# Moving the low-half subtraction of the FFN activations from the vector engine to GpSimd, interleaved with the adaLN weight loads on that queue

A Trainium2 kernel in raw Bass, reviewed for correctness before it was run.

## The reference

~~~python
import math
import jax, jax.numpy as jnp
from jax import lax
import numpy as np
D_MODEL = 2048
BATCH = 1
SEQ = 256
DEPTH = 2
GRID_W = 64
CTX_LEN = 256
N_MIXERS = 2
N_ATTN = (DEPTH + N_MIXERS - 1) // N_MIXERS
N_CONV = DEPTH // N_MIXERS
DIFF_HEADS = 8
HEAD_DIM = 128
V_HEAD_DIM = 2 * HEAD_DIM
QK_WIDTH = DIFF_HEADS * 2 * HEAD_DIM
V_WIDTH = DIFF_HEADS * V_HEAD_DIM
QKV_WIDTH = 2 * QK_WIDTH + V_WIDTH
ROPE_THETA = 10000.0
Q_BLOCK = 128
CONV_W = 3
D_FF = 5632
N_MOD = 6
EPS = 1e-6
kernel_name = "hybrid_diffattn_shortconv_dit_trunk"
def rmsnorm(x, gain=None):
    xf = x.astype(jnp.float32)
    y = (xf * lax.rsqrt(jnp.mean(xf * xf, axis=-1, keepdims=True) + EPS)).astype(x.dtype)
    return y if gain is None else y * gain
def adaln(cond, w_ada, b_ada):
    mod = jax.nn.silu(cond) @ w_ada + b_ada
    return jnp.split(mod, N_MOD, axis=-1)
def modulate(h, shift, scale):
    return h * (1.0 + scale) + shift
def dwconv3(x, w):
    xp = jnp.pad(x, ((0, 0), (1, 1), (0, 0)))
    return xp[:, :-2] * w[0] + xp[:, 1:-1] * w[1] + xp[:, 2:] * w[2]
def axial_rope_tables(n_tokens):
    rows = n_tokens // GRID_W
    row = jnp.repeat(jnp.arange(rows, dtype=jnp.float32), GRID_W)
    col = jnp.tile(jnp.arange(GRID_W, dtype=jnp.float32), rows)
    half = HEAD_DIM // 2
    inv_freq = 1.0 / (ROPE_THETA ** (jnp.arange(0, half, 2, dtype=jnp.float32) / half))
    ang_r = row[:, None] * inv_freq
    ang_c = col[:, None] * inv_freq
    return (jnp.cos(ang_r), jnp.sin(ang_r), jnp.cos(ang_c), jnp.sin(ang_c))
def _rot_half(x, cos, sin):
    x1, x2 = jnp.split(x, 2, axis=-1)
    return jnp.concatenate([x1 * cos - x2 * sin, x2 * cos + x1 * sin], axis=-1)
def apply_axial_rope(x, tables):
    cr, sr, cc, sc = [t[None, :, None, None, :].astype(x.dtype) for t in tables]
    xr, xcol = jnp.split(x, 2, axis=-1)
    return jnp.concatenate([_rot_half(xr, cr, sr), _rot_half(xcol, cc, sc)], axis=-1)
def diff_attn_core(q, k, v, lam):
    s = jnp.einsum('bqhid,bkhid->bhiqk', q, k) * (HEAD_DIM ** -0.5)
    p = jax.nn.softmax(s.astype(jnp.float32), axis=-1)
    a = p[:, :, 0] - lam * p[:, :, 1]
    return jnp.einsum('bhqk,bkhe->bqhe', a.astype(v.dtype), v)
def latent_diff_attn(q, k_all, v_all, lam):
    b, t = q.shape[0], q.shape[1]
    nb = t // Q_BLOCK
    qb = q.reshape(b, nb, Q_BLOCK, DIFF_HEADS, 2, HEAD_DIM).transpose(1, 0, 2, 3, 4, 5)
    out = lax.map(lambda qblk: diff_attn_core(qblk, k_all, v_all, lam), qb)
    return out.transpose(1, 0, 2, 3, 4).reshape(b, t, DIFF_HEADS, V_HEAD_DIM)
def diff_head_out(o, subln_gain, lam_init, w_o):
    o = rmsnorm(o, subln_gain) * (1.0 - lam_init)
    return o.reshape(o.shape[0], o.shape[1], V_WIDTH) @ w_o
def split_qk(y, t):
    b = y.shape[0]
    return y.reshape(b, t, DIFF_HEADS, 2, HEAD_DIM)
def diff_attn_mixer(hl, hc, w_qkv, w_o, lq1, lk1, lq2, lk2, subln_gain, lam_init, rope_tables, need_ctx_out):
    b, t = hl.shape[0], hl.shape[1]
    lc = hc.shape[1]
    lam = (jnp.exp(jnp.sum(lq1.astype(jnp.float32) * lk1.astype(jnp.float32)))
           - jnp.exp(jnp.sum(lq2.astype(jnp.float32) * lk2.astype(jnp.float32))) + lam_init)
    yl = hl @ w_qkv
    ql = apply_axial_rope(split_qk(yl[..., :QK_WIDTH], t), rope_tables)
    kl = apply_axial_rope(split_qk(yl[..., QK_WIDTH:2 * QK_WIDTH], t), rope_tables)
    vl = yl[..., 2 * QK_WIDTH:].reshape(b, t, DIFF_HEADS, V_HEAD_DIM)
    if need_ctx_out:
        yc = hc @ w_qkv
        qc = split_qk(yc[..., :QK_WIDTH], lc)
        kv_c = yc[..., QK_WIDTH:]
    else:
        kv_c = hc @ w_qkv[:, QK_WIDTH:]
    kc = split_qk(kv_c[..., :QK_WIDTH], lc)
    vc = kv_c[..., QK_WIDTH:].reshape(b, lc, DIFF_HEADS, V_HEAD_DIM)
    k_all = jnp.concatenate([kl, kc], axis=1)
    v_all = jnp.concatenate([vl, vc], axis=1)
    out_l = diff_head_out(latent_diff_attn(ql, k_all, v_all, lam), subln_gain, lam_init, w_o)
    out_c = None
    if need_ctx_out:
        out_c = diff_head_out(diff_attn_core(qc, kc, vc, lam), subln_gain, lam_init, w_o)
    return out_l, out_c
def short_conv_mixer(h, w_in, conv_w, w_out):
    y = h @ w_in
    gb, gc, xv = jnp.split(y, 3, axis=-1)
    return (gb * dwconv3(gc * xv, conv_w)) @ w_out
def conv_ffn(h, w_up, conv_w, w_down):
    u = dwconv3(h @ w_up, conv_w)
    g, v = jnp.split(u, 2, axis=-1)
    return (jax.nn.silu(g) * v) @ w_down
def setup_inputs(seed: int = 0) -> dict:
    key = jax.random.key(seed)
    ks = jax.random.split(key, 24)
    f32 = jnp.float32
    nrm = lambda k, shape, s: jax.random.normal(k, shape, f32) * s
    d = D_MODEL
    return {
        "x": nrm(ks[0], (BATCH, SEQ, d), 1.0),
        "c": nrm(ks[1], (BATCH, d), 1.0),
        "ctx": nrm(ks[2], (BATCH, CTX_LEN, d), 1.0),
        "c_ctx": nrm(ks[3], (d,), 1.0),
        "w_ada": nrm(ks[4], (DEPTH, d, N_MOD * d), 0.5 * d ** -0.5),
        "b_ada": nrm(ks[5], (DEPTH, N_MOD * d), 0.02),
        "attn_w_qkv": nrm(ks[6], (N_ATTN, d, QKV_WIDTH), d ** -0.5),
        "attn_w_o": nrm(ks[7], (N_ATTN, V_WIDTH, d), V_WIDTH ** -0.5),
        "attn_lambda_q1": nrm(ks[8], (N_ATTN, HEAD_DIM), 0.1),
        "attn_lambda_k1": nrm(ks[9], (N_ATTN, HEAD_DIM), 0.1),
        "attn_lambda_q2": nrm(ks[10], (N_ATTN, HEAD_DIM), 0.1),
        "attn_lambda_k2": nrm(ks[11], (N_ATTN, HEAD_DIM), 0.1),
        "attn_subln_gain": 1.0 + nrm(ks[12], (N_ATTN, V_HEAD_DIM), 0.02),
        "sconv_w_in": nrm(ks[13], (N_CONV, d, 3 * d), d ** -0.5),
        "sconv_conv": nrm(ks[14], (N_CONV, CONV_W, d), CONV_W ** -0.5),
        "sconv_w_out": nrm(ks[15], (N_CONV, d, d), d ** -0.5),
        "ffn_w_up": nrm(ks[16], (DEPTH, d, 2 * D_FF), d ** -0.5),
        "ffn_conv": nrm(ks[17], (DEPTH, CONV_W, 2 * D_FF), CONV_W ** -0.5),
        "ffn_w_down": nrm(ks[18], (DEPTH, D_FF, d), D_FF ** -0.5),
        "final_gain": 1.0 + nrm(ks[19], (d,), 0.02),
    }
def reference(x, c, ctx, c_ctx, w_ada, b_ada, attn_w_qkv, attn_w_o, attn_lambda_q1, attn_lambda_k1,
              attn_lambda_q2, attn_lambda_k2, attn_subln_gain, sconv_w_in, sconv_conv, sconv_w_out,
              ffn_w_up, ffn_conv, ffn_w_down, final_gain):
    n_tokens = x.shape[1]
    rope_tables = axial_rope_tables(n_tokens)
    last_attn = max(i for i in range(DEPTH) if i % N_MIXERS == 0)
    xl, xc = x, ctx
    for i in range(DEPTH):
        ctx_update = i < last_attn
        ctx_read = i <= last_attn and i % N_MIXERS == 0
        sh1, sc1, g1, sh2, sc2, g2 = [m[:, None, :] for m in adaln(c, w_ada[i], b_ada[i])]
        hl = modulate(rmsnorm(xl), sh1, sc1)
        if ctx_update or ctx_read:
            csh1, csc1, cg1, csh2, csc2, cg2 = adaln(c_ctx, w_ada[i], b_ada[i])
            hc = modulate(rmsnorm(xc), csh1, csc1)
        if i % N_MIXERS == 0:
            a = i // N_MIXERS
            lam_init = 0.8 - 0.6 * math.exp(-0.3 * i)
            yl, yc = diff_attn_mixer(hl, hc, attn_w_qkv[a], attn_w_o[a], attn_lambda_q1[a], attn_lambda_k1[a],
                                     attn_lambda_q2[a], attn_lambda_k2[a], attn_subln_gain[a], lam_init,
                                     rope_tables, ctx_update)
        else:
            j = i // N_MIXERS
            yl = short_conv_mixer(hl, sconv_w_in[j], sconv_conv[j], sconv_w_out[j])
            if ctx_update:
                yc = short_conv_mixer(hc, sconv_w_in[j], sconv_conv[j], sconv_w_out[j])
        xl = xl + g1 * yl
        xl = xl + g2 * conv_ffn(modulate(rmsnorm(xl), sh2, sc2), ffn_w_up[i], ffn_conv[i], ffn_w_down[i])
        if ctx_update:
            xc = xc + cg1 * yc
            xc = xc + cg2 * conv_ffn(modulate(rmsnorm(xc), csh2, csc2), ffn_w_up[i], ffn_conv[i], ffn_w_down[i])
    return rmsnorm(xl, final_gain)
_drawn_inputs = setup_inputs
def setup_inputs(seed=0):
    import zlib
    import numpy as np
    out = dict(_drawn_inputs(seed))
    spreads = {}
    factors = {'attn_lambda_q1': 5.025,
     'attn_lambda_k1': 6.644,
     'attn_lambda_q2': 5.146,
     'attn_lambda_k2': 4.212,
     'attn_subln_gain': 8.0,
     'final_gain': 2.919}
    for name, (base, spread) in spreads.items():
        noise = np.random.default_rng([zlib.crc32(name.encode()), seed]).standard_normal(out[name].shape)
        drawn = base * np.exp(spread * noise) if base else spread * noise
        out[name] = __import__('jax').numpy.asarray(drawn.astype(out[name].dtype))
    for name, factor in factors.items():
        out[name] = (out[name] * factor).astype(out[name].dtype)
    return out
~~~

## The kernel before

This version passed the check below.

Parts that the change does not touch are left out, as marked.

~~~python
import concourse.bass as bass
from concourse import mybir
from contextlib import ExitStack
import math
F32 = mybir.dt.float32
F32R = mybir.dt.float32r
ACT = mybir.ActivationFunctionType
ALU = mybir.AluOpType
AX_X = mybir.AxisListType.X
P = 128
D = 2048
T = 256
KT = D // P
HEADS = 8
QK = 2048
D_FF = 5632
FT = D_FF // P
GRID_W = 64
HEAD_DIM = 128
SCALE = HEAD_DIM ** -0.5
EPS = 1e-6
LAM_INIT = 0.8 - 0.6 * math.exp(-0.3 * 0)
SLAB = 256
RING = 4
KU = 4
VSLAB = 512
ADA_COLS = 512
ADA_SLABS = 6 * D // ADA_COLS
ADA_FIRST = 2 * D // ADA_COLS
ADA_SLOTS, ADA_SLOTS_KV = 2, 4
PHASES = {"k": (8, 4), "q": (8, 4), "o": (8, 4), "up0": (44, 4), "dn0": (8, 12),
          "sin": (24, 4), "so": (8, 4), "up1": (44, 4), "dn1": (8, 12)}
V_UNITS = 32
UNITS, SLABS = {}, {}
# ... lines 35 to 40 left out
CONV = (246, 246 + 3 * 88 + 3 * 16)
SCONV = 246 + 3 * 88
VECS = 246 + 3 * 88 + 3 * 16 + 3 * 88
SH1, SC1, G1, SH2, SC2, G2 = (16 * n for n in range(6))
SC1_1, SH1_1 = 0, 16
NORMS = ((B0 + SC2, B0 + SH2), (B1 + SC1_1, B1 + SH1_1), (B1 + SC2, B1 + SH2))
ADA_AT = {"k": 2, "q": 10, "up0": 12, "dn0": 23, "sin": 28, "up1": 36}
ADA_WIDE = 12
ADA_UP = {"up0": 11, "up1": 4}
O_FIRST = ((0, 0), (0, 1), (1, 0), (1, 1), (0, 2), (1, 2), (0, 3), (1, 3))
# ... lines 51 to 56 left out
def program(nc, x, c, ctx_in, c_ctx, w_ada, b_ada, w_qkv, w_o, lq1, lk1, lq2, lk2, subln, w_in, conv_in,
# ... lines 58 to 65 left out
    with ExitStack() as scope:
        KB = 1024
# ... lines 68 to 106 left out
        mod_rows = at("mod_rows", [2, 2, ADA_COLS], F32, at_ada + 4 * KB)
        start_sum = at("start_sum", [P, 2, ADA_COLS], F32, at_ada)
        squares = at("squares", [P, D], F32, at_lo)
        v_rows = at("v_rows", [P, 4, D], F32, at_u)
# ... lines 111 to 124 left out
        rope_sin = at("rope_sin", [P, T], F32, at_res + 5 * KB)
        act = at("act", [P, FT, 2 * T], F32R, at_u)
        z = at("z", [P, KT, 2 * T], F32R, at_u)
        y = at("y", [P, 2, T], F32, at_u + 88 * KB)
        part_a = at("part_a", [P, 2, T], F32, at_u + 90 * KB)
        part_b = at("part_b", [P, 2, T], F32, at_u + 92 * KB)
        part_c = at("part_c", [P, 2, T], F32, at_u + 94 * KB)
# ... lines 132 to 160 left out
        ps = scope.enter_context(nc.psum_tensor("ps", [P, 8, 512], F32))
        sem = lambda name: scope.enter_context(nc.semaphore(name))
# ... lines 163 to 188 left out
        taps_mid, taps_first, taps_done = sem("taps_mid"), sem("taps_first"), sem("taps_done")
        silu_made, gated, act_hi_made, act_made = sem("silu_made"), sem("gated"), sem("act_hi_made"), sem("act_made")
        gx_made, z_mul, z_hi_made, z_made = sem("gx_made"), sem("z_mul"), sem("z_hi_made"), sem("z_made")
        res_made, sq_made, sq_added = sem("res_made"), sem("sq_made"), sem("sq_added")
# ... lines 193 to 204 left out
        def wait(eng, s, n):
            if isinstance(n, int) and n <= 0:
                return
            eng.wait_ge(s, n)
        def first(i, h):
            return isinstance(i, int) and i == 0 and h == 0
        def loop(eng, n, body):
            body(0)
            if n > 1:
                with eng.Fori(1, n) as i:
                    body(i)
        def pair_loop(eng, body):
            body(0)
            body(1)
            with eng.Fori(2, 4) as i:
                body(i)
        def o_loop(eng, body):
            body(1)
            with eng.Fori(2, 4) as i:
                body(i)
        def up_loop(eng, phase, body):
            body(0, True)
            with eng.Fori(1, ADA_UP[phase]) as i:
                body(i, True)
            if ADA_UP[phase] < FT // 4:
                with eng.Fori(ADA_UP[phase], FT // 4) as i:
                    body(i, False)
        @block.sync
        def _(sp):
            def ada_rows(q, col):
                return ada_w[0][:, 2 * q:2 * q + 2, col:col + ADA_COLS]
            def to_multiply(n):
                g, q = n // 8 + 1, n % 8
                wait(sp, start_used, n - 3)
                sp.dma_start(start_ring[:, n % 4, :, :], ada_rows(q, SH1 * P + g * ADA_COLS)).then_inc(start_full[n % 4], 16)
            def to_sum(n):
                g, q = n // 8 + 1, n % 8
                if n < 4:
                    sp.wait_ge(first_used, 8)
                else:
                    wait(sp, start_step, 4 * (n - 3))
                sp.dma_start(sums_slot(n), ada_rows(q, SC1 * P + g * ADA_COLS)).then_inc(sums_full[n % 4], 16)
            def load(quad, slot, w, tile, n_tiles, col):
                wait(sp, lo_made, 4 * quad + slot - 3)
                sp.dma_start(raw[:, slot, 0:n_tiles, :], w[:, tile:tile + n_tiles, bass.ds(col, SLAB)]
                             ).then_inc(raw_full[slot], 16)
            wide = raw[:, :, :, :].rearrange("p r (t h) n -> p r t (h n)", h=2)
            def v_unit(n):
                g, slab, k = n // 8, n % 8 // 2, n % 2
                wait(sp, lo_made, n - 3)
                sp.dma_start(wide[:, n % 4, :, :], qkv_w[:, 4 * g + 2 * k:4 * g + 2 * k + 2, slab * VSLAB + 2 * QK:(slab + 1) * VSLAB + 2 * QK]
                             ).then_inc(raw_full[n % 4], 16)
            for b, col in enumerate((SC1, SH1)):
                for q in range(8):
                    sp.dma_start(first_chunk(b, q), ada_rows(q, col * P)).then_inc(first_full[8 * b + q], 16)
                    if b == 1 and q == 4:
                        v_unit(0)
# ... lines 262 to 268 left out
            for n in range(28, V_UNITS):
                v_unit(n)
            with sp.Fori(0, 8) as s:
                for k in range(4):
                    load(s + UNITS["k"] // 4, k, qkv_w, 4 * k, 4, s * SLAB + QK)
            def plain(phase, w, base):
                with sp.Fori(0, 8) as s:
                    for k in range(4):
                        load(s + UNITS[phase] // 4, k, w, 4 * k, 4, s * SLAB + base)
            def up(phase, w):
                with sp.Fori(0, FT // 2) as j:
                    for h in range(2):
                        for k in range(4):
                            load(2 * j + (UNITS[phase] // 4 + h), k, w, 4 * k, 4, j * SLAB + h * D_FF)
            def down(phase, w):
                with sp.Fori(0, 8) as s:
                    for k in range(12):
                        tile, n = down_tiles(k)
                        load(3 * s + (UNITS[phase] // 4 + k // 4), k % 4, w, tile, n, s * SLAB)
            plain("q", qkv_w, 0)
            for n, (s, k) in enumerate(O_FIRST):
                load(UNITS["o"] // 4 + n // 4, n % 4, o_w, 4 * k, 4, s * SLAB)
            with sp.Fori(2, 8) as s:
                for k in range(4):
                    load(s + UNITS["o"] // 4, k, o_w, 4 * k, 4, s * SLAB)
            up("up0", up_w[0])
            down("dn0", dn_w[0])
            with sp.Fori(1, 9) as n:
                for h, first in ((0, D), (1, 2 * D), (2, 0)):
                    for k in range(4):
                        load(3 * n + (UNITS["sin"] // 4 + h - 3), k, in_w, 4 * k, 4, n * SLAB + (first - SLAB))
            plain("so", out_w, 0)
            up("up1", up_w[1])
            down("dn1", dn_w[1])
            for t in range(2):
                sp.wait_ge(fin_scaled[t], 1)
                sp.dma_start(out_rows[:, t, :], out_tok[:, t, :]).then_inc(fin_stored, 16)
            sp.wait_ge(fin_stored, 32)
        @block.gpsimd
        def _(pool):
            nc.gpsimd.memset(ones[:, :], 1.0).then_inc(ones_made, 1)
            rows = lambda v: v.rearrange("(t p) -> t p", p=P)
            r = vec_rows
            loads = [(r[0:16, 1, :], rows(b_ada[1])[16:32]), (r[16:32, 1, :], rows(b_ada[1])[0:16]),
                     (r[32:96, 1, :], rows(b_ada[1])[32:96]), (r[96:112, 1, :], rows(final_gain)),
                     (r[112:114, 1, :], rows(subln[0])), (r[114:115, 1, :], lq1), (r[115:116, 1, :], lk1),
                     (r[116:117, 1, :], lq2), (r[117:118, 1, :], lk2)]
            for n in range(3):
                loads += [(r[0:88, 2 + n, :], rows(conv_ffn[0, n])), (r[88:104, 2 + n, :], rows(conv_in[0, n])),
                          (r[0:88, 5 + n, :], rows(conv_ffn[1, n]))]
            for dst, src in loads:
                pool.dma_start(dst, src).then_inc(vecs_loaded, 16)
            assert len(loads) == 18
            def ada_slab(j, layer, col, slots=ADA_SLOTS):
                for q in range(8):
                    if isinstance(j, int) and q == 0:
                        pool.wait_ge(xs_ready, 8)
                        pool.dma_start(rope_cos[:, :], rope_cos_in).then_inc(rope_loaded, 16)
                        pool.dma_start(rope_sin[:, :], rope_sin_in).then_inc(rope_loaded, 16)
                    wait(pool, ada_step, 16 * j + (2 * q + 2 - 2 * slots))
                    pool.dma_start(ada_slot(q % slots),
                                   ada_w[layer][:, 2 * q:2 * q + 2, bass.ds(col, ADA_COLS)]
                                   ).then_inc(ada_full[q % slots], 16)
            loop(pool, ADA_WIDE, lambda j: ada_slab(j, 0, j * ADA_COLS + ADA_FIRST * ADA_COLS, ADA_SLOTS_KV))
            pool.wait_ge(w_used, UNITS["o"])
            pool.dma_start(x_again[:, :, :], x_rows).then_inc(xt_loaded, 16)
            for layer, first_slab, end, col in ((0, ADA_WIDE, 16, (ADA_FIRST + ADA_WIDE) * ADA_COLS), (1, 16, 20, SC1 * P), (1, 20, 24, 0),
                                                (1, 24, 40, G1 * P)):
                with pool.Fori(first_slab, end) as j:
                    ada_slab(j, layer, j * ADA_COLS + (col - first_slab * ADA_COLS))
        @block.scalar
        def _(se):
            se.dma_start(ident[:, :], ident_in).then_inc(ident_loaded, 16)
            rows = lambda v: v.rearrange("(t p) -> t p", p=P)
            se.dma_start(vec_rows[96:112, 0, :], rows(c[0])).then_inc(vec0_loaded, 16)
            se.dma_start(vec_rows[112:128, 0, :], rows(c_ctx)).then_inc(vec0_loaded, 16)
            se.dma_start(vec_rows[0:96, 0, :], rows(b_ada[0])).then_inc(vec0_loaded, 16)
            se.dma_start(x_tok[:, :, :], x_rows).then_inc(x_loaded, 16)
            se.dma_start(ctx_tok[:, :, :], ctx_rows).then_inc(ctx_loaded, 16)
            se.wait_ge(vec0_made, 1)
            nc.scalar.activation(cond[:, :, :], vec[:, COND:COND + 32].rearrange("p (c k) -> p c k", c=2), ACT.Silu).then_inc(cond_made, 1)
            for n, (loaded, tok) in enumerate(((x_loaded, x_tok), (ctx_loaded, ctx_tok))):
                se.wait_ge(loaded, 16)
                for t in range(2):
                    wait(se, rows_squared, 2 * n + t)
                    nc.scalar.activation(squares[:, :], tok[:, t, :], ACT.Square,
                                         accum_out=row_sum[:, 2 * n + t:2 * n + t + 1]).then_inc(rows_squared, 1)
                se.wait_ge(rows_inv, n + 1)
                nc.scalar.activation(row_rstd[:, 2 * n:2 * n + 2], row_inv[:, 2 * n:2 * n + 2], ACT.Sqrt).then_inc(rows_rstd, 1)
            def keep_ctx(i):
                se.wait_ge(xn_turned, 8 + i + 1)
                nc.scalar.activation(xn_c[:, 2 * i:2 * i + 2, :], ps[:, i % 2, :].rearrange("p (k t) -> p k t", k=2), ACT.Copy
                                     ).then_inc(ctx_kept, 1)
            def copy_rows(b, n):
                if n < 2:
                    se.wait_ge(first_used, 8 * n + 8)
                else:
                    se.wait_ge(start_used, 8 * n - 8)
                wait(se, mod_turned, n)
                nc.scalar.activation(mod_rows[:, b, :], ps[0:2, 7 - b, :], ACT.Copy).then_inc(mod_copied, 1)
            def modulate(g, m):
                se.wait_ge(mod_made, 2 * g + 2)
                xn, dst, table = ((xn_l, xs, vec), (xn_c, cs, ctx_mod))[m]
                for k in range(4 * g, 4 * g + 4):
                    last = nc.scalar.activation(xn[:, k, :], xn[:, k, :], ACT.Identity,
                                                scale=table[:, SC1 + k:SC1 + k + 1], bias=table[:, SH1 + k:SH1 + k + 1])
                last.then_inc(h_made, 1)
                se.wait_ge(h_made, 2 * g + (m + 1))
# ... lines 377 to 410 left out
            def copy_a(phase, s, bank, dst, per_slab=4):
                if phase == "o" and isinstance(s, int) and s == 0:
                    se.wait_ge(w_used, UNITS["o"] + O_FIRST.index((0, 3)) + 1)
                else:
# ... lines 415 to 448 left out
            def gained(s):
                wait(se, fin_turned, s)
                for m in range(2):
                    last = nc.scalar.activation(part_a[:, m, :], res[:, bass.ds(2 * s + m, 1), :], ACT.Copy,
                                                scale=vec[:, bass.ds(2 * s + (FGAIN + m), 1)])
                last.then_inc(fin_gained, 1)
# ... lines 455 to 458 left out
            def norm_tail(n_norm):
                se.wait_ge(inv_made, n_norm + 1)
                nc.scalar.activation(part_c[:, 1, :], part_c[:, 0, :], ACT.Sqrt).then_inc(rstd_made, 1)
                with se.Fori(0, 4) as i:
                    for b in range(2):
                        n = 2 * i + b
# ... lines 465 to 478 left out
            def up_silu(phase, j):
                se.wait_ge(taps_done, 2 * j + (TAPS[phase] + 1))
                nc.scalar.activation(part_a[:, :, :], part_a[:, :, :], ACT.Silu).then_inc(silu_made, 1)
            def up_hi(phase, j):
                se.wait_ge(gated, j + (PAIRS[phase] + 1))
                nc.scalar.activation(act[:, bass.ds(2 * j, 2), 0:T], part_a[:, :, :], ACT.Copy).then_inc(act_hi_made, 1)
            def g_point(k, phase, j, h):
                if k == 2:
                    up_copy(phase, j, 0, h)
                if k == 3:
                    wait(se, act_made, j + PAIRS[phase])
                    up_mid(phase, j, 0, part_a)
            def v_up_point(k, phase, j, h):
                if k == 0:
# ... lines 493 to 497 left out
            def k_pair(i):
                for h in range(2):
                    for k in range(4):
                        hi(2 * i + (UNITS["k"] // 4 + h), k)
                        if not first(i, h):
                            k_point(k, 2 * i + (h - 1), 1 - h)
            loop(se, 4, k_pair)
# ... lines 505 to 534 left out
            def attention_point(k, h, parity):
                at = lambda m: not isinstance(h, int) or 0 <= h + m < HEADS
                if k == 0:
                    if at(-1):
# ... lines 539 to 561 left out
            def keep_x(*parts):
                if parts[0] == 0:
                    se.wait_ge(ada_step, 16 * ADA_WIDE)
                for n in parts:
                    se.wait_ge(xt_turned, n + 1)
                    nc.scalar.activation(res[:, 2 * n:2 * n + 2, :], ps[:, 4 + n % 2, :].rearrange("p (k t) -> p k t", k=2), ACT.Copy).then_inc(xt_kept, 1)
            se.wait_ge(ada_added, ADA_WIDE - 1)
            o_hi_unit = lambda n: hi(UNITS["o"] // 4 + n // 4, n % 4)
            for k in range(4):
# ... lines 571 to 589 left out
            def o_pair(i):
                for h in range(2):
                    for k in range(4):
# ... lines 593 to 595 left out
                        if isinstance(i, int) and h == 1 and k == 3:
                            se.wait_ge(ada_added, ADA_WIDE)
                        res_point(k, "o", 2 * i + (h - 1), 1 - h, RES["o"])
            o_loop(se, o_pair)
            def up(phase, tail):
# ... lines 601 to 613 left out
                up_loop(se, phase, four)
            def down(phase, up_phase):
                def pair(i):
                    for h in range(2):
# ... lines 618 to 699 left out
        def _(ve):
# ... lines 701 to 742 left out
            ve.wait_ge(plus_one, 2)
            def add_mod(col, products):
                for m, table in enumerate((vec, ctx_mod)):
                    v = table[:, col:col + 4]
                    last = nc.vector.tensor_tensor(v, v, products[:, m, :], ALU.add)
                last.then_inc(mod_made, 1)
            def low_h(g, m):
                xn, dst = ((xn_l, xs), (xn_c, cs))[m]
                ve.wait_ge(h_hi, 2 * g + (m + 1))
                nc.vector.tensor_tensor(dst[:, 4 * g:4 * g + 4, T:2 * T], xn[:, 4 * g:4 * g + 4, :],
                                        dst[:, 4 * g:4 * g + 4, 0:T], ALU.subtract).then_inc(xs_ready, 1)
            def start_chunk(g, q):
                n = 8 * (g - 1) + q
# ... lines 756 to 766 left out
            def lo(quad, slot, n_tiles=KU):
                ve.wait_ge(hi_made, 4 * quad + (slot + 1))
                nc.vector.tensor_tensor(w_lo[:, slot, 0:n_tiles, :], raw[:, slot, 0:n_tiles, :],
                                        w_hi[:, slot, 0:n_tiles, :], ALU.subtract).then_inc(lo_made, 1)
            turned = lambda v: v.rearrange("p (k c) -> p c k", c=2)
            ve.wait_ge(cond_made, 1)
            ve.wait_ge(mod_turned, 1)
            add_mod(SC1, turned(ps[:, 4, 0:8]))
            ve.wait_ge(lam_exped, 1)
            nc.vector.tensor_tensor(neg_lam[:, :], lam_exp[:, 1:2], lam_exp[:, 0:1], ALU.subtract).then_inc(lam_part, 1)
            ve.wait_ge(lam_part, 1)
            nc.vector.tensor_scalar(neg_lam[:, :], neg_lam[:, :], LAM_INIT, None, ALU.subtract).then_inc(lam_made, 1)
            ve.wait_ge(mod_turned, 2)
            add_mod(SH1, turned(ps[:, 5, 0:8]))
# ... lines 781 to 791 left out
            def ada_chunk(j, q, sums=ada_sum, buffers=1):
# ... lines 793 to 795 left out
                else:
                    slot = q % ADA_SLOTS
                    ve.wait_ge(ada_full[slot], 64 * j + 16 * (q // ADA_SLOTS + 1 - 2 * ADA_WIDE))
                for b in range(2):
                    t = 2 * q + b
# ... lines 801 to 808 left out
            def ada_add(j, bank=6):
                ve.wait_ge(ada_reduced, j + 1)
                v = vec[:, bass.ds(4 * j + 4 * ADA_FIRST, 4)]
                nc.vector.tensor_tensor(v, v, ps[:, bank, 0:4], ALU.add).then_inc(ada_added, 1)
            for g in range(4):
                for u in range(8):
# ... lines 815 to 819 left out
                    if g < 3:
                        for q in sums_at(u):
                            start_chunk(g + 1, q)
                        if u == 7:
                            ve.wait_ge(start_reduced, g + 1)
                            ve.wait_ge(mod_turned, g + 3)
                            add_mod(SC1 + 4 * g + 4, ps[:, 7, 0:8].rearrange("p (c k) -> p c k", c=2))
                            add_mod(SH1 + 4 * g + 4, turned(ps[:, 7, 8:16]))
                            low_h(g + 1, 0)
# ... lines 829 to 855 left out
            def ada_in_24(phase, i, n):
                if phase == "sin":
                    ada_two(2 * i + ADA_AT[phase], n)
                elif isinstance(i, int):
                    ada_two(ADA_AT[phase], n)
                else:
# ... lines 862 to 866 left out
            def rope(r, dst, n_slabs):
                if isinstance(r, int) and r == 0:
                    ve.wait_ge(rope_loaded, 32)
                ve.wait_ge(acc_read, n_slabs + 1)
# ... lines 871 to 886 left out
            def res_point(k, phase, s, h, gate):
                if k == 2:
# ... lines 889 to 895 left out
                    last.then_inc(res_made, 1)
                if k == 3 and not (isinstance(s, int) and s == 7):
                    n = s + RES[phase]
                    ve.wait_ge(sq_made, n + 1)
                    if isinstance(s, int) and s == 0:
                        nc.vector.tensor_copy(part_b[:, :, :], part_c[:, :, :]).then_inc(sq_added, 1)
                    else:
                        ve.wait_ge(sq_added, n)
                        nc.vector.tensor_tensor(part_b[:, :, :], part_b[:, :, :], part_c[:, :, :], ALU.add).then_inc(sq_added, 1)
            def norm_tail(n_norm):
# ... lines 906 to 914 left out
                def low(n):
                    ve.wait_ge(xh_hi, n + (8 * n_norm + 1))
                    for m in range(2):
                        last = nc.vector.scalar_tensor_tensor(out=xs[:, bass.ds(2 * n + m, 1), T:2 * T], in0=xm[:, bass.ds(2 * n + m, 1), T:2 * T],
                                                              scalar=vec[:, bass.ds(2 * n + (NORMS[n_norm][1] + m), 1)],
                                                              in1=xs[:, bass.ds(2 * n + m, 1), 0:T], op0=ALU.add, op1=ALU.subtract)
                    last.then_inc(xs_ready, 1)
                scaled(0)
                scaled(1)
                scaled(2)
                low(0)
                with ve.Fori(0, 2) as i:
                    for b in range(2):
                        low(2 * i + (b + 1))
                        scaled(2 * i + (b + 3))
                low(5)
                scaled(7)
                low(6)
                low(7)
            def taps(phase, j, which, part):
                n = j + TAPS[phase] if phase == "sin" else 2 * j + (TAPS[phase] + which)
                ve.wait_ge(taps_mid, n + 1)
                for m in range(2):
                    last = nc.vector.scalar_tensor_tensor(out=part[:, m, 1:T], in0=y[:, m, 0:T - 1],
                                                          scalar=vec[:, bass.ds(2 * j + tap_column(phase, which, m, 0), 1)],
                                                          in1=part[:, m, 1:T], op0=ALU.mult, op1=ALU.add)
                last.then_inc(taps_first, 1)
                ve.wait_ge(taps_first, n + 1)
                for m in range(2):
                    last = nc.vector.scalar_tensor_tensor(out=part[:, m, 0:T - 1], in0=y[:, m, 1:T],
                                                          scalar=vec[:, bass.ds(2 * j + tap_column(phase, which, m, 2), 1)],
                                                          in1=part[:, m, 0:T - 1], op0=ALU.mult, op1=ALU.add)
                last.then_inc(taps_done, 1)
            def g_point(k, phase, j, h):
                if k == 2:
                    add_b(2 * j + SLABS[phase], 2 * h, y[:, :, :])
                if k == 3:
                    taps(phase, j, 0, part_a)
            def v_up_point(k, phase, j, h):
                if k == 2:
                    add_b(2 * j + (SLABS[phase] + 1), 2 * h, y[:, :, :])
                if k == 3:
                    taps(phase, j, 1, part_b)
            def gate_pair(phase, j):
                n = j + PAIRS[phase]
                ve.wait_ge(silu_made, n + 1)
                ve.wait_ge(taps_done, 2 * j + (TAPS[phase] + 2))
                nc.vector.tensor_tensor(part_a[:, :, :], part_a[:, :, :], part_b[:, :, :], ALU.mult).then_inc(gated, 1)
            def low_pair(phase, j):
                ve.wait_ge(act_hi_made, j + (PAIRS[phase] + 1))
                nc.vector.tensor_tensor(act[:, bass.ds(2 * j, 2), T:2 * T], part_a[:, :, :], act[:, bass.ds(2 * j, 2), 0:T],
                                        ALU.subtract).then_inc(act_made, 1)
            def k_pair(i):
                for h in range(2):
                    for k in range(4):
                        lo(2 * i + (UNITS["k"] // 4 + h), k)
                        if not first(i, h):
                            k_point(k, 2 * i + (h - 1), 1 - h)
                        elif k < 2:
                            add_v(V_UNITS - 2 + k)
                        ada_in_pair("k", i, h, k)
            loop(ve, 4, k_pair)
            def row_max(h, t):
                n = 2 * h + t
                ve.wait_ge(scores_made, 2 * n + 2)
                nc.vector.reduce_max(s_max[:, :], ps[:, 4:6, :], AX_X).then_inc(max_made, 1)
                ve.wait_ge(max_made, n + 1)
                nc.vector.tensor_scalar(s_neg[:, :], s_max[:, :], -SCALE, None, ALU.mult).then_inc(neg_made, 1)
            def combine(h, t):
                n = 2 * h + t
                ve.wait_ge(exp_done, 2 * n + 2)
                nc.vector.reciprocal(s_inv[:, :], s_sum[:, :]).then_inc(sum_inv, 1)
                ve.wait_ge(sum_inv, n + 1)
                nc.vector.tensor_scalar(s_lam[:, :], s_inv[:, 1:2], neg_lam[:, 0:1], None, ALU.mult).then_inc(lam_scaled, 1)
                ve.wait_ge(lam_scaled, n + 1)
                nc.vector.tensor_scalar(probs[:, 1, :], probs[:, 1, :], s_lam[:, 0:1], None, ALU.mult).then_inc(p1_scaled, 1)
                ve.wait_ge(p1_scaled, n + 1)
                nc.vector.scalar_tensor_tensor(out=probs[:, 0, :], in0=probs[:, 0, :], scalar=s_inv[:, 0:1],
                                               in1=probs[:, 1, :], op0=ALU.mult, op1=ALU.add).then_inc(a_made, 1)
            def keep_o(h, t, parity):
                ve.wait_ge(o_made, 2 * h + (t + 1))
                if t == 0:
                    wait(ve, o_turned, h - 1)
                nc.vector.tensor_copy(o_rows[:, parity, t, :], ps[:, 7, 0:T]).then_inc(o_copied, 1)
            def invert(h):
# ... lines 1000 to 1011 left out
            def low_o(h):
                ve.wait_ge(o_hi, h + 1)
                nc.vector.tensor_tensor(heads_out[:, bass.ds(2 * h, 2), T:2 * T], o_feat[:, :, :], heads_out[:, bass.ds(2 * h, 2), 0:T],
                                        ALU.subtract).then_inc(xs_ready, 1)
            def attention_point(k, h, parity):
                at = lambda m: not isinstance(h, int) or 0 <= h + m < HEADS
                if k == 0:
                    if at(-2):
# ... lines 1020 to 1071 left out
            attention_point(3, 7, 1)
            o_lo_unit(5)
            attention_point(0, 8, 0)
            attention_point(1, 8, 0)
            attention_point(2, 8, 0)
            o_lo_unit(6)
            attention_point(3, 8, 0)
            attention_point(0, 9, 1)
            attention_point(1, 9, 1)
            o_lo_unit(7)
            attention_point(3, 9, 1)
            ve.wait_ge(xt_kept, 8)
            def o_pair(i):
                for h in range(2):
                    for k in range(4):
                        lo(2 * i + (UNITS["o"] // 4 + h), k)
                        if isinstance(i, int) and h == 0 and k < 2:
                            res_point(k + 2, "o", 0, 0, B0 + G1)
                        if isinstance(i, int) and h == 0 and k == 3:
                            ada_add(ADA_WIDE - 1)
                        res_point(k, "o", 2 * i + (h - 1), 1 - h, B0 + G1)
            o_loop(ve, o_pair)
            def up(phase, tail):
                def four(i, ada):
                    for p in range(2):
                        for h in range(2):
                            for k in range(4):
                                lo(4 * i + (UNITS[phase] // 4 + 2 * p + h), k)
                                if first(i, p + h):
                                    tail(k)
                                elif h == 0:
                                    v_up_point(k, phase, 2 * i + (p - 1), 1)
                                else:
                                    if not first(i, p):
                                        if k == 0:
                                            gate_pair(phase, 2 * i + (p - 1))
                                        if k == 1:
                                            low_pair(phase, 2 * i + (p - 1))
                                    g_point(k, phase, 2 * i + p, 0)
                                n = 8 * p + 4 * h + k
                                if ada:
                                    j = i + ADA_AT[phase]
                                    if n == 3 and first(i, p + h):
                                        ada_chunk(j, 2)
                                    if n < 8 and not (n == 2 and first(i, p + h)):
                                        ada_chunk(j, n)
                                    if n == 14:
                                        ada_add(j)
                up_loop(ve, phase, four)
            def down(phase, up_phase, gate, ada):
                def pair(i):
                    for h in range(2):
                        for k in range(12):
                            lo(6 * i + (UNITS[phase] // 4 + 3 * h + k // 4), k % 4, down_tiles(k)[1])
                            if ada:
                                ada_in_24(phase, i, 12 * h + k)
                            if first(i, h):
                                v_up_point(k, up_phase, FT // 2 - 1, 1)
                                if k == 4:
                                    gate_pair(up_phase, FT // 2 - 1)
                                if k == 5:
                                    low_pair(up_phase, FT // 2 - 1)
                            else:
                                res_point(k, phase, 2 * i + (h - 1), 1 - h, gate)
                loop(ve, 4, pair)
            def o_tail(k):
                res_point(k, "o", 7, 1, B0 + G1)
                if k == 3:
                    norm_tail(0)
            up("up0", o_tail)
            down("dn0", "up0", B0 + G2, True)
            def sin_point(k, j, h, which):
                n = 3 * j + (SLABS["sin"] + which)
                if which == 0 and k == 2:
                    add_b(n, 2 * h, part_a[:, :, :])
                if which == 1:
                    if k == 2:
                        add_b(n, 2 * h, y[:, :, :])
                        ve.wait_ge(acc_read, n + 1)
                        nc.vector.tensor_tensor(y[:, :, :], y[:, :, :], part_a[:, :, :], ALU.mult).then_inc(gx_made, 1)
                    if k == 3:
                        taps("sin", j, 0, part_b)
                if which == 2:
                    if k == 2:
                        add_b(n, 2 * h, part_c[:, :, :])
                        ve.wait_ge(acc_read, n + 1)
                        ve.wait_ge(taps_done, j + (TAPS["sin"] + 1))
                        nc.vector.tensor_tensor(part_c[:, :, :], part_c[:, :, :], part_b[:, :, :], ALU.mult).then_inc(z_mul, 1)
                    if k == 3:
                        ve.wait_ge(z_hi_made, j + 1)
                        nc.vector.tensor_tensor(z[:, bass.ds(2 * j, 2), T:2 * T], part_c[:, :, :], z[:, bass.ds(2 * j, 2), 0:T],
                                                ALU.subtract).then_inc(z_made, 1)
            def sin_six(i):
                for n in range(6):
                    for k in range(4):
# ... lines 1167 to 1177 left out
            def so_pair(i):
                for h in range(2):
                    for k in range(4):
# ... lines 1181 to 1183 left out
                        else:
                            res_point(k, "so", 2 * i + (h - 1), 1 - h, B1 + G1)
            loop(ve, 4, so_pair)
            def so_tail(k):
                res_point(k, "so", 7, 1, B1 + G1)
                if k == 3:
                    norm_tail(2)
            up("up1", so_tail)
            down("dn1", "up1", B1 + G2, False)
            for k in range(4):
                res_point(k, "dn1", 7, 1, B1 + G2)
# ... lines 1195 to 1204 left out
        def _(pe):
# ... lines 1206 to 1225 left out
            def multiply(b, q, rows):
# ... lines 1227 to 1229 left out
                return last
            def multiply_first(b, *qs):
                for q in qs:
                    pe.wait_ge(first_full[8 * b + q], 16)
                    multiply(b, q, first_chunk(b, q)).then_inc(first_used, 1)
# ... lines 1235 to 1495 left out
            def down(phase, ada):
                def pair(i):
                    for h in range(2):
# ... lines 1499 to 1502 left out
                        for k in range(12):
                            tile, n = down_tiles(k)
                            if first(i, h) and k in (0, 11):
                                pe.wait_ge(act_made, PAIRS_END[phase] - (1 if k == 0 else 0))
                            unit(6 * i + (UNITS[phase] // 4 + 3 * h + k // 4), k % 4, 2 * h, act, tile, n, k == 0, k == 11)
                            if phase == "dn1" and k == 4 and not first(i, h):
# ... lines 1509 to 1548 left out
RES = {"o": 0, "dn0": 8, "so": 16, "dn1": 24}
TAPS = {"up0": 0, "sin": 44, "up1": 52}
PAIRS = {"up0": 0, "up1": 22}
PAIRS_END = {"dn0": 22, "dn1": 44}
# ... lines 1553 to 1556 left out
_INS = ["x", "c", "ctx", "c_ctx", "w_ada", "b_ada", "attn_w_qkv", "attn_w_o", "attn_lambda_q1", "attn_lambda_k1",
        "attn_lambda_q2", "attn_lambda_k2", "attn_subln_gain", "sconv_w_in", "sconv_conv", "sconv_w_out",
        "ffn_w_up", "ffn_conv", "ffn_w_down", "final_gain"]
def _rope_tables(np):
# ... lines 1561 to 1563 left out
    col = np.tile(np.arange(GRID_W, dtype=np.float32), T // GRID_W)
# ... lines 1565 to 1568 left out
def kernel(**inputs):
# ... lines 1570 to 1575 left out
    def give(name, a):
        arrays[f"in_{name}_dram"] = a
        args.append(nc.dram_tensor(f"in_{name}_dram", a.shape, _mybir.dt.from_np(a.dtype), kind="ExternalInput").ap())
# ... lines 1579 to 1584 left out
    o = nc.dram_tensor("out_0_dram", (1, T, D), _mybir.dt.float32, kind="ExternalOutput").ap()
# ... lines 1586 to 1589 left out
~~~

## The change

The change takes `low_pair`, which computes the residual half of the split FFN activation, off the busy vector engine and runs it on GpSimd. GpSimd otherwise only issues the adaLN weight DMAs in this stretch. The pool program is rewritten so that each up-projection trip issues most of a slab's loads, computes one pair's residual, issues the last load and computes the second pair. The last pair of each up phase and the slabs of the later phases follow in order.

~~~diff
--- before.py
+++ after.py
@@ -318,11 +318,11 @@
                           (r[0:88, 5 + n, :], rows(conv_ffn[1, n]))]
             for dst, src in loads:
                 pool.dma_start(dst, src).then_inc(vecs_loaded, 16)
             assert len(loads) == 18
-            def ada_slab(j, layer, col, slots=ADA_SLOTS):
-                for q in range(8):
-                    if isinstance(j, int) and q == 0:
+            def ada_slab(j, layer, col, slots=ADA_SLOTS, qs=range(8)):
+                for q in qs:
+                    if isinstance(j, int) and j == 0 and q == 0:
                         pool.wait_ge(xs_ready, 8)
                         pool.dma_start(rope_cos[:, :], rope_cos_in).then_inc(rope_loaded, 16)
                         pool.dma_start(rope_sin[:, :], rope_sin_in).then_inc(rope_loaded, 16)
                     wait(pool, ada_step, 16 * j + (2 * q + 2 - 2 * slots))
@@ -331,12 +331,38 @@
                                    ).then_inc(ada_full[q % slots], 16)
             loop(pool, ADA_WIDE, lambda j: ada_slab(j, 0, j * ADA_COLS + ADA_FIRST * ADA_COLS, ADA_SLOTS_KV))
             pool.wait_ge(w_used, UNITS["o"])
             pool.dma_start(x_again[:, :, :], x_rows).then_inc(xt_loaded, 16)
-            for layer, first_slab, end, col in ((0, ADA_WIDE, 16, (ADA_FIRST + ADA_WIDE) * ADA_COLS), (1, 16, 20, SC1 * P), (1, 20, 24, 0),
-                                                (1, 24, 40, G1 * P)):
+            def low_pair(phase, j):
+                pool.wait_ge(act_hi_made, j + (PAIRS[phase] + 1))
+                nc.gpsimd.tensor_tensor(act[:, bass.ds(2 * j, 2), T:2 * T], part_a[:, :, :], act[:, bass.ds(2 * j, 2), 0:T],
+                                        ALU.subtract).then_inc(act_made, 1)
+            def slabs(layer, first_slab, end, col):
                 with pool.Fori(first_slab, end) as j:
                     ada_slab(j, layer, j * ADA_COLS + (col - first_slab * ADA_COLS))
+            def up_slab(j, layer, col, phase, i):
+                ada_slab(j, layer, col, qs=range(0, 7))
+                if not (isinstance(i, int) and i == 0):
+                    low_pair(phase, 2 * i - 1)
+                ada_slab(j, layer, col, qs=(7,))
+                low_pair(phase, 2 * i)
+            up_slab(12, 0, (ADA_FIRST + 12) * ADA_COLS, "up0", 0)
+            with pool.Fori(1, 4) as i:
+                up_slab(i + 12, 0, i * ADA_COLS + (ADA_FIRST + 12) * ADA_COLS, "up0", i)
+            with pool.Fori(4, 8) as i:
+                up_slab(i + 12, 1, i * ADA_COLS + (SC1 * P - 4 * ADA_COLS), "up0", i)
+            with pool.Fori(8, 11) as i:
+                up_slab(i + 12, 1, i * ADA_COLS - 8 * ADA_COLS, "up0", i)
+            low_pair("up0", 21)
+            slabs(1, 23, 24, 3 * ADA_COLS)
+            slabs(1, 24, 36, G1 * P)
+            up_slab(36, 1, G1 * P + 12 * ADA_COLS, "up1", 0)
+            with pool.Fori(1, 4) as i:
+                up_slab(i + 36, 1, i * ADA_COLS + (G1 * P + 12 * ADA_COLS), "up1", i)
+            with pool.Fori(4, 11) as i:
+                low_pair("up1", 2 * i - 1)
+                low_pair("up1", 2 * i)
+            low_pair("up1", 21)
         @block.scalar
         def _(se):
             se.dma_start(ident[:, :], ident_in).then_inc(ident_loaded, 16)
             rows = lambda v: v.rearrange("(t p) -> t p", p=P)
@@ -959,12 +985,8 @@
                 n = j + PAIRS[phase]
                 ve.wait_ge(silu_made, n + 1)
                 ve.wait_ge(taps_done, 2 * j + (TAPS[phase] + 2))
                 nc.vector.tensor_tensor(part_a[:, :, :], part_a[:, :, :], part_b[:, :, :], ALU.mult).then_inc(gated, 1)
-            def low_pair(phase, j):
-                ve.wait_ge(act_hi_made, j + (PAIRS[phase] + 1))
-                nc.vector.tensor_tensor(act[:, bass.ds(2 * j, 2), T:2 * T], part_a[:, :, :], act[:, bass.ds(2 * j, 2), 0:T],
-                                        ALU.subtract).then_inc(act_made, 1)
             def k_pair(i):
                 for h in range(2):
                     for k in range(4):
                         lo(2 * i + (UNITS["k"] // 4 + h), k)
@@ -1101,13 +1123,10 @@
                                     tail(k)
                                 elif h == 0:
                                     v_up_point(k, phase, 2 * i + (p - 1), 1)
                                 else:
-                                    if not first(i, p):
-                                        if k == 0:
-                                            gate_pair(phase, 2 * i + (p - 1))
-                                        if k == 1:
-                                            low_pair(phase, 2 * i + (p - 1))
+                                    if k == 0 and not first(i, p):
+                                        gate_pair(phase, 2 * i + (p - 1))
                                     g_point(k, phase, 2 * i + p, 0)
                                 n = 8 * p + 4 * h + k
                                 if ada:
                                     j = i + ADA_AT[phase]
@@ -1128,10 +1147,8 @@
                             if first(i, h):
                                 v_up_point(k, up_phase, FT // 2 - 1, 1)
                                 if k == 4:
                                     gate_pair(up_phase, FT // 2 - 1)
-                                if k == 5:
-                                    low_pair(up_phase, FT // 2 - 1)
                             else:
                                 res_point(k, phase, 2 * i + (h - 1), 1 - h, gate)
                 loop(ve, 4, pair)
             def o_tail(k):
~~~

## The check

The check is the build for the chip, then a run in the instruction-level simulator with its race detector on. The run must end, and the outputs must be finite and agree with the reference within bounds. The ways it can end:

A. it passes
B. a data race: two accesses to the same memory (SBUF, PSUM or DRAM) that nothing orders, a PSUM bank conflict among them
C. a semaphore race: a wait that different increments can meet, or an increment or clear that is not ordered with a wait and can change what the wait sees
D. deadlock or hang: instructions wait on each other for ever, whether the build finds the cycle, the simulator stops, or the run times out
E. NaN or inf turns up in an output or on the way
F. wrong values: finite, but they differ from the reference by more than the check allows
G. a read of memory that was never written or still holds another tile's data, or an access out of bounds
H. the build refuses the kernel: no space, an operand or instruction that the hardware rules do not allow, or a check of the builder such as low-precision accumulation
I. the chip stops the program with an error

## The review, before the run

**Pair counts.** `FT // 2` is 22 pairs per up phase. For `up0`, `up_slab` with i = 0..10 covers pair 0, then 1,2 up to 19,20, and `low_pair("up0", 21)` ends it. For `up1`, i = 0..3 covers 0..6, the bare loop over 4..10 covers 7..20, and 21 follows. `act_made` therefore still reaches 22 and 44, now from GpSimd alone.

**Slab columns.** Slabs 12..15, 16..19, 20..22, 23, 24..35 and 36..39 give the old layers and columns. Slab 23 is layer 1 at `3 * ADA_COLS`, and slab 39 ends at column 12288 = 6·D. The added `j == 0` guard keeps `rope_loaded` at 32, although slabs 12 and 36 now also arrive as Python ints.

**Ordering of `part_a` and `act`.**
- The pool read of `part_a` follows `gated` through the scalar engine's `act_hi_made`.
- The next overwrite is behind scalar's `wait(se, act_made, j + PAIRS[phase])`. The vector `taps` then wait on `taps_mid`.
- After an up phase, PE waits for `PAIRS_END` at k = 11, so later users of `part_a` come after pair 21.
- The new writes of `act` sit behind the scalar write of the same pair, and PE's wait for `PAIRS_END` stands between them and the reuse of the `at_u` region by `z`, so that reuse stays ordered.

**Operands.** `part_a` and `act` are in SBUF, so the rule in the Trainium skill's "PSUM — Partial Sum Buffer" that GpSimd cannot touch PSUM is not broken. An F32R output from GpSimd is new in the code shown and leaves a small build risk. The arithmetic is the same subtraction.

**Pool queue inside an up trip.** Pool now blocks on compute in the same in-order stream that feeds `ada_chunk`, so every load behind a `low_pair` must not be needed before that pair's `gate_pair`.
- In trip i, `gate_pair(2i-1)` runs at n = 4, ahead of `ada_chunk(j, 4)`.
- Load q = 6 waits for `ada_step` 16j + 10, which is chunk 4 consumed.
- `low_pair(2i-1)` can then run, and q = 7 waits for chunk 5. Chunk 7 is consumed only at n = 7.
- Scalar's wait for `act_made` ≥ 2i at k = 3 is met by then.
- `low_pair(2i)` follows the gate at n = 12, and the next slab's q = 0 is needed only in the next trip. There is no cycle here.

**Pool queue at the change from `up0` to `dn0`.** This place deserves the least trust. Pool runs `low_pair("up0", 21)` and only then `slabs(1, 23, 24, 3 * ADA_COLS)`. No load of slab 23 is issued until `act_hi_made` reaches 22.

That needs `gated` 22 from `gate_pair(up_phase, FT // 2 - 1)`, which the vector engine runs in `down` at `k == 4`. In the same unit loop, `ada_in_24(phase, i, 12 * h + k)` stands before the gate. For i = 0 it calls `ada_two(23, n)` from n = 0.

If that reaches `ada_chunk(23, 0)` at any n ≤ 4, vector waits for an `ada_full` count of 64·23 + 16·(1 − 24) = 1104. At that point the slot has 32·12 + 64·11 = 1088. The missing 16 come from a DMA behind pool's wait, pool waits for scalar, scalar waits for `gated`, and vector has not reached the gate. Nothing breaks that circle.

Before the change pool ran no `low_pair`, so slab 23's first two chunks could be prefetched. The body of `ada_two` is not shown. It must place 16 chunks and the additions of two slabs in 24 points, so a start at n = 0 is far likelier than one at n ≥ 5. The split at q = 7 that protects the up trips is missing here. `up1` has no such exposure, because no slab follows 39.

Chances: A 24%, B 3%, C 2%, D 64%, E 1%, F 1%, G 1%, H 4%, I 0%.

Forecast: D

## The result

The version deadlocked.

~~~text
DeadlockException: Deadlock detected!
simulate(): machine quiescent with 43 timeline(s) still parked — deadlock:
  core 0 I-13945: parked on DeviceAcquire { device: Engine { engine: PE, component: WAIT_STAGE }, role: OTHER, parts: DeviceParts { mask: 65535, mode: 0 } }
  core 0 I-13945: parked on SemWait { wait: SyncWait { sync_type: semaphore, id: 166, ant_name: Some("lo_made"), wait_mode: sem_ge_imm, wait_value: Some(306), wait_reg: None }, receive_overhead_ns: 29 }
  core 0 I-13946: parked on DeviceAcquire { device: Engine { engine: PE, component: WAIT_STAGE }, role: OTHER, parts: DeviceParts { mask: 65535, mode: 0 } }
  core 0 I-13947: parked on DeviceAcquire { device: Engine { engine: PE, component: WAIT_STAGE }, role: OTHER, parts: DeviceParts { mask: 65535, mode: 0 } }
  core 0 I-13948: parked on DeviceAcquire { device: Engine { engine: PE, component: WAIT_STAGE }, role: OTHER, parts: DeviceParts { mask: 65535, mode: 0 } }
  core 0 I-13949: parked on DeviceAcquire { device: Engine { engine: PE, component: WAIT_STAGE }, role: OTHER, parts: DeviceParts { mask: 65535, mode: 0 } }
  core 0 I-13950: parked on DeviceAcquire { device: Engine { engine: PE, component: WAIT_STAGE }, role: OTHER, parts: DeviceParts { mask: 65535, mode: 0 } }
  core 0 I-13951: parked on DeviceAcquire { device: Engine { engine: PE, component: WAIT_STAGE }, role: OTHER, parts: DeviceParts { mask: 65535, mode: 0 } }
  core 0 I-13952: parked on DeviceAcquire { device: Engine { engine: PE, component: WAIT_STAGE }, role: OTHER, parts: DeviceParts { mask: 65535, mode: 0 } }
  core 0 I-1396
~~~

## The repair

A later version passed the same check. Against the failing version:

~~~diff
--- before.py
+++ after.py
@@ -346,20 +346,21 @@
                 ada_slab(j, layer, col, qs=(7,))
                 low_pair(phase, 2 * i)
             up_slab(12, 0, (ADA_FIRST + 12) * ADA_COLS, "up0", 0)
             with pool.Fori(1, 4) as i:
                 up_slab(i + 12, 0, i * ADA_COLS + (ADA_FIRST + 12) * ADA_COLS, "up0", i)
             with pool.Fori(4, 8) as i:
                 up_slab(i + 12, 1, i * ADA_COLS + (SC1 * P - 4 * ADA_COLS), "up0", i)
             with pool.Fori(8, 11) as i:
                 up_slab(i + 12, 1, i * ADA_COLS - 8 * ADA_COLS, "up0", i)
+            ada_slab(23, 1, 3 * ADA_COLS, qs=range(5))
             low_pair("up0", 21)
-            slabs(1, 23, 24, 3 * ADA_COLS)
+            ada_slab(23, 1, 3 * ADA_COLS, qs=range(5, 8))
             slabs(1, 24, 36, G1 * P)
             up_slab(36, 1, G1 * P + 12 * ADA_COLS, "up1", 0)
             with pool.Fori(1, 4) as i:
                 up_slab(i + 36, 1, i * ADA_COLS + (G1 * P + 12 * ADA_COLS), "up1", i)
             with pool.Fori(4, 11) as i:
                 low_pair("up1", 2 * i - 1)
                 low_pair("up1", 2 * i)
             low_pair("up1", 21)
         @block.scalar
~~~

## Why

**The lines.** In the changed pool program, `low_pair("up0", 21)` stands before `slabs(1, 23, 24, 3 * ADA_COLS)`. Pool runs its stream in order, so no load of slab 23 is issued until the wait in front of that pair's subtraction is met.

**Code order on each engine.**
- Pool: `low_pair("up0", 21)` waits for `act_hi_made` ≥ 21 + 0 + 1 = 22. The loads of slab 23 come after it.
- Scalar: `up_hi` waits for `gated` ≥ 22 before it makes that increment.
- Vector: in the first trip of `down("dn0", ...)`, each k runs `lo`, then `ada_in_24(phase, i, 12 * h + k)`. Only at `k == 4` does it run `gate_pair(up_phase, FT // 2 - 1)`, the source of the 22nd `gated`.

**The circle.** Vector reaches the slab-23 points before its gate. Chunk 0 needs `ada_full[0]` ≥ 64·23 + 16·(1 − 24) = 1104. Slabs 0–11 gave that slot 12·32 = 384, and slabs 12–22 gave 11·64 = 704, in total 1088. The missing 16 belong to a load behind pool's wait. So vector waits for pool, pool for scalar, and scalar for vector.

**The message.** PE is parked on `lo_made` ≥ 306. Summing the phases from `V_UNITS` puts `dn0` at 32 + 32 + 32 + 32 + 176 = 304. The lines that fill `UNITS` are left out, but the waits in `load` and `v_unit` fit this numbering. A count of 306 is then the second unit of `dn0`, k = 1.

PE in that position suggests vector had done `lo` for k = 0 and not for k = 1. Between those two stands `ada_in_24` with n = 0, while vector's `v_up_point` does nothing at k = 0. PE is therefore a victim of the circle and not a member.

**The repair.** Two lines do the work. `ada_slab(23, 1, 3 * ADA_COLS, qs=range(5))` now comes before `low_pair("up0", 21)`, and `qs=range(5, 8)` replaces the whole-slab loop after it.

- With five loads ahead, vector can consume chunks 0–4. If it takes one chunk per point from n = 0, that carries it through n = 4 to the gate.
- Load q = 4 itself waits for `ada_step` 16·23 + 6, which is three chunks consumed, so it needs nothing past the gate.
- Load q = 5 waits for 16·23 + 8, which is four chunks, and those are consumed before the gate.

This cures the fault: the loads needed before the gate no longer stand behind something that needs the gate. The passing run shows it. The diff contains nothing else, so the up-phase interleaving, the `j == 0` guard and the GpSimd arithmetic all stand unchanged in a version that passed.

**What is not settled.** The printed message is cut off before it names pool, scalar or vector, so the circle comes from code order and from the repair. The body of `ada_two` is left out, so one chunk per point is inferred. No version with one to four early loads was run; the failing version had none.

## On a chip

Yes, it would hang on a chip as well: the waits are ordinary semaphore waits in in-order instruction streams, and none of them can be met. This rests on the code and on the Trainium skill's "Debugging Trainium Hangs", which lists an unsatisfiable set of semaphore waits as a cause of kernel hangs; no chip run is shown.

## The review in hindsight

The forecast was right, and it named the circle that the repair breaks. The step that decided it was setting the order in pool, `low_pair("up0", 21)` then `slabs(1, 23, 24, 3 * ADA_COLS)`, against the order in vector, `ada_in_24` then the gate at `k == 4`. The counts 1104 and 1088 then showed which increment was missing.

The review hedged because `ada_two` is left out. Its argument that 16 chunks in 24 points favour a start at n = 0 agrees with the parked `lo_made` value of 306.

The suspicion about an F32R output from GpSimd is closed by the result: the build went through, and the repaired version passed with the same instruction.

## What to carry to other kernels

When compute is moved onto an engine whose in-order queue also issues loads, each load behind a new wait must not be needed by any engine on its way to the event that ends that wait. Check the steady trips, and check separately the hand-over from one phase to the next, where the consumer's order of chunk and gate may differ. Count the semaphore value at the first chunk of the new phase against the increments already issued. In a deadlock listing, the engine printed first may only be a victim.
